# A change to a kernel

A Trainium2 kernel in raw Bass. Each change is traced through the code before it is run; then its result is given, and at the end why.

## The inputs

From the reference program:

~~~python
D_MODEL = 1024
BATCH = 1
SEQ = 256
DEPTH = 1
DEC_BATCH = 1
DEC_SEQ = 256
PAST_LEN = 128
GRID_W = 64
NA_HEADS = 8
NA_HEAD_DIM = 64
NA_WIDTH = NA_HEADS * NA_HEAD_DIM
NA_ROWS = 8
NA_COLS = 16
NA_KEY_COLS = 2 * NA_COLS
SG_WIDTH = 512
SG_GROUPS = 4
SG_GROUP_DIM = SG_WIDTH // SG_GROUPS
SG_CHUNK = 128
CV_WIDTH = 512
CV_KERNEL = 31
IN_WIDTH = 3 * NA_WIDTH + 2 * SG_WIDTH + 2 * CV_WIDTH
SPLIT_POINTS = (NA_WIDTH, 2 * NA_WIDTH, 3 * NA_WIDTH, 3 * NA_WIDTH + SG_WIDTH,
                3 * NA_WIDTH + 2 * SG_WIDTH, 3 * NA_WIDTH + 2 * SG_WIDTH + CV_WIDTH)
N_BRANCH = 3
N_EXPERTS = 16
N_GROUPS = 4
EXPERTS_PER_GROUP = N_EXPERTS // N_GROUPS
TOP_K = 2
EXPERT_FF = 512
ALPHA = (2 * DEPTH) ** 0.25
BETA = (8 * DEPTH) ** -0.25
LN_EPS = 1e-5
NEG_INF = -1e30
kernel_name = "hybrid_na_sgmlp_conv_moe_encoder"
~~~

The reference program's inputs, by name, type and shape:

~~~text
x_prompt: float32 [1, 256, 1024]
x_sample: float32 [1, 256, 1024]
emb_ln_g: float32 [1024]
emb_ln_b: float32 [1024]
w_in: float32 [1, 1024, 3584]
b_in: float32 [1, 3584]
w_gate: float32 [1, 1024, 3072]
b_gate: float32 [1, 3072]
rpb: float32 [1, 8, 15, 31]
w_a_o: float32 [1, 512, 1024]
sg_ln_g: float32 [1, 512]
sg_ln_b: float32 [1, 512]
w_s: float32 [1, 4, 128, 128]
b_s: float32 [1, 4, 128]
w_b_o: float32 [1, 512, 1024]
conv_w: float32 [1, 31, 512]
conv_b: float32 [1, 512]
cv_ln_g: float32 [1, 512]
cv_ln_b: float32 [1, 512]
w_c_o: float32 [1, 512, 1024]
w_o: float32 [1, 1024, 1024]
b_o: float32 [1, 1024]
ln1_g: float32 [1, 1024]
ln1_b: float32 [1, 1024]
w_router: float32 [1024, 16]
b_router: float32 [16]
w_e1: float32 [1, 16, 1024, 512]
w_e3: float32 [1, 16, 1024, 512]
w_e2: float32 [1, 16, 512, 1024]
ln2_g: float32 [1, 1024]
ln2_b: float32 [1, 1024]
~~~

## The kernel

This version passes the check below. Parts that the changes do not touch are left out, as marked.

~~~python
from contextlib import ExitStack
import concourse.bass as bass
from concourse import mybir
P = 128
F32 = mybir.dt.float32
F32R = mybir.dt.float32r
I32 = mybir.dt.int32
ALU = mybir.AluOpType
ACT = mybir.ActivationFunctionType
AX = mybir.AxisListType
D = 1024
DC = D // P
T = 512
TT = T // P
SEQ = 256
W = 512
WC = W // P
# ... lines 18 to 23 left out
SHIFT = (0, -8, -16)
TAPS = 31
HALO = TAPS // 2
EXPERTS = 16
SLOTS = 128
# ... lines 29 to 32 left out
RAW = 6
MORE = 6
RING = RAW + 3 * MORE
SPLIT = 3
M_SPLIT = 4
M_AHEAD = M_SPLIT - 1
# ... lines 39 to 46 stand in the diff
U_MERGE = 28
U_LAST = U_MERGE + 24
U_WO = U_LAST + 12
R_CONV = 2
U_MOE = U_WO + 8
U_OVER = U_MOE + 12 * EXPERTS
class Banks:
    def __init__(self):
        self.used, self.full, self.at = [0] * 8, [0] * 8, {}
    def use(self, name, bank, unit=None):
        self.loop(1, 0, [(name, bank, unit)])
    def loop(self, times, units, uses):
        used, full = list(self.used), list(self.full)
        for name, bank, unit in uses:
# ... lines 61 to 63 left out
        for name, bank, _ in uses:
# ... lines 65 to 67 left out
def plan_banks():
# ... lines 69 to 91 left out
    for r in range(4):
        for n in range(2):
# ... lines 94 to 98 left out
            for d in range(2):
                b.use(("branch", r, n, d), 4 * n + 2 + d, u + 2)
    for r in range(4):
        u = U_LAST + 3 * r
        for d in range(2):
            b.use(("gate", r, 2, d), 4 * (r % 2) + d, u + d)
        for d in range(2):
            b.use(("branch", r, 2, d), 4 * (r % 2) + 2 + d, u + 2)
# ... lines 107 to 117 stand in the diff
def encoder_layer(nc, A, out_prompt, out_sample):
    banks = plan_banks()
    ctx = ExitStack()
    m_used, m_full = list(banks.used), list(banks.full)
    def sem(name):
        return ctx.enter_context(nc.semaphore(name))
# ... lines 124 to 129 left out
    def sb(stack, name, shape, dt=F32):
        return stack.enter_context(nc.sbuf_tensor(name, [P] + shape, dt))
# ... lines 132 to 134 left out
    const = sb(ctx, "const", [C_ALL])
    vec = sb(ctx, "vec", [V_ALL])
# ... lines 137 to 139 left out
    rstd = sb(ctx, "rstd", [TT])
    var_eps = sb(ctx, "var_eps", [TT])
    minus_half = sb(ctx, "minus_half", [TT])
    mu_rstd = sb(ctx, "mu_rstd", [TT])
    overflow = sb(ctx, "overflow", [1], I32)
# ... lines 145 to 147 left out
    ident = const[:, C_IDENT:C_IDENT + P]
    before = const[:, C_BEFORE:C_BEFORE + P]
    iota = const[:, C_IOTA:C_IOTA + P]
    ones = const[:, C_ONES:C_ONES + P]
    token = const[:, C_TOKEN:C_TOKEN + TT]
# ... lines 153 to 163 left out
    bias = sb(early, "bias", [WC, 4, P])
# ... lines 165 to 178 left out
    rows_v = sb(first, "rows_v", [P])
# ... lines 180 to 185 left out
    branch_hi.append(sb(late, "branch2_hi", [WC, T], F32R))
    branch_lo.append(sb(late, "branch2_lo", [WC, T], F32R))
    gate = sb(late, "gate", [2, 2, T])
    part = sb(late, "part", [2, T])
    conv_ln = sb(late, "conv_ln", [3, T])
    late.close()
# ... lines 192 to 197 stand in the diff
    residual = ExitStack()
    ln1_g = sb(residual, "ln1_g", [D])
    ln1_b = sb(residual, "ln1_b", [D])
    b_o = sb(residual, "b_o", [D])
    emb_g = sb(residual, "emb_g", [D])
    emb_b = sb(residual, "emb_b", [D])
# ... lines 204 to 209 stand in the diff
    y_first = sb(tail, "y_first", [TT, D])
    y_second = sb(tail, "y_second", [TT, D])
    tail.close()
# ... lines 213 to 228 stand in the diff
    position = sb(moe, "position", [TT, EXPERTS])
    info = sb(moe, "info", [TT, EXPERTS, 4], F32R)
    gates = sb(moe, "gates", [TT, EXPERTS])
    most = sb(moe, "most", [1])
    onehot = sb(moe, "onehot", [2, TT, SLOTS], F32R)
# ... lines 234 to 236 left out
    slot_none = sb(moe, "slot_none", [1])
    slot_info = sb(moe, "slot_info", [2, 2])
    slot_kept = sb(moe, "slot_kept", [2, 2])
# ... lines 240 to 248 stand in the diff
    h = sb(moe, "h", [FF])
    hT_hi = sb(moe, "hT_hi", [4, SLOTS], F32R)
    hT_lo = sb(moe, "hT_lo", [4, SLOTS], F32R)
    y = sb(moe, "y", [2, D])
    raw_late = sb(moe, "raw_late", [MORE, UNIT])
    psum = [ctx.enter_context(nc.psum_tensor(f"bank{b}", [P, 512], F32)) for b in range(8)]
    const_loaded = sem("const_loaded")
    rows_loaded = sem("rows_loaded")
    w_s_loaded = sem("w_s_loaded")
    x_loaded = [sem(f"x_loaded{t}") for t in range(TT)]
    early_loaded = sem("early_loaded")
    rpb_copied = sem("rpb_copied")
    bias_loaded = sem("bias_loaded")
    raw_loaded = [sem(f"raw_loaded{s}") for s in range(RING)]
# ... lines 263 to 268 left out
    dve_step = sem("dve_step")
# ... lines 270 to 305 left out
    late_loaded = sem("late_loaded")
    ln2_loaded = sem("ln2_loaded")
    normalised = sem("normalised")
# ... lines 309 to 315 stand in the diff
    onehot_ready = sem("onehot_ready")
    token_ready = sem("token_ready")
    rows_ready = sem("rows_ready")
# ... lines 319 to 333 left out
    def bank(name):
        return psum[banks.at[name][0]]
    def filled(name, i=None):
        b, _, full, unit, units, _, more = banks.at[name]
        if unit is None:
            return psum_full[b], nth(full + 1, more, i)
        return unit_used, nth(unit + 1, units, i)
# ... lines 341 to 343 left out
    def drained(name, i=None):
        b, used, _, _, _, more, _ = banks.at[name]
        return psum_free[b], nth(used + 1, more, i)
    def frees(name):
        return psum_free[banks.at[name][0]]
    def fills(name):
        return psum_full[banks.at[name][0]]
# ... lines 351 to 357 left out
    def raw_there(j, per=0, i=None):
# ... lines 359 to 361 left out
        before = U_MOE // RAW if s // MORE == 1 else 0
        if j < U_OVER:
            turn, ring = (j - U_MOE) // RING, RING
        else:
            turn, ring = (U_OVER - U_MOE) // RING + (j - U_OVER) // (RING // 2), RING // 2
        at = s % MORE if s // MORE == 1 else RAW + (s if s < MORE else s - RAW)
# ... lines 368 to 374 left out
    def tokens_of(t):
        return slice(t * P, (t + 1) * P)
# ... lines 377 to 381 left out
    def column(at):
        return vec[:, at:at + 1]
# ... lines 384 to 410 left out
    def _(sp):
# ... lines 412 to 432 left out
        def load_bias(h2, hp, qr):
            for pat, j in ((0, 0), (1, 1), (2, 3)):
                at = (2 * hp + h2) * heads + (7 - qr) * table_row + 15 + SHIFT[pat]
# ... lines 436 to 467 left out
        def load_gates(u, r, n):
            for d in range(2):
                at = n * D + (2 * r + d) * P
# ... lines 471 to 535 left out
    def _(act):
        act.dma_start(const[:], A["consts"]).then_inc(const_loaded, 16)
        for at, n, a in ((V_IN, 28, "b_in"), (V_GATE, 24, "b_gate"), (V_CONVB, 4, "conv_b"),
                         (V_CVG, 4, "cv_ln_g"), (V_CVB, 4, "cv_ln_b")):
            act.dma_start(rows_v[at:at + n, :], A[a][0].rearrange("(r c) -> r c", c=P)).then_inc(rows_loaded, 16)
        for at, a in ((V_EMBG, "emb_ln_g"), (V_EMBB, "emb_ln_b")):
# ... lines 542 to 545 left out
        def cast_hi(j, per=0, i=None):
            act.wait_ge(*raw_there(j, per, i))
            if U_MOE <= j < U_MOE + M_SPLIT:
                act.wait_ge(unit_used, U_MOE)
            elif j >= U_MOE:
                act.wait_ge(unit_used, nth(j - M_SPLIT + 1, per, i))
            elif j >= SPLIT:
                act.wait_ge(unit_used, nth(j - SPLIT + 1, per, i))
            act.copy(hi_slot(j), raw_slot(j)).then_inc(hi_cast, 1)
        for t in range(TT):
            act.wait_ge(rstd_ready, t + 1)
            act.activation(x_in[:, t, :], x_in[:, t, :], ACT.Identity, scale=rstd[:, t:t + 1],
                           bias=mu_rstd[:, t:t + 1]).then_inc(x0_normal, 1)
        act.wait_ge(*drained("vectors"))
        for c in range(DC + 1):
            if c < DC:
# ... lines 562 to 564 left out
                act.activation(conv[:, c % WC, :], bank(("x0T", c))[:], ACT.Identity, scale=column(V_EMBG + c),
                               bias=column(V_EMBB + c)).then_inc(x0T_full, 1)
# ... lines 567 to 571 left out
        def glu(c):
# ... lines 573 to 575 left out
            act.activation(tmp[:, 0, :], bank(("glu_g", c))[:], ACT.Sigmoid,
                           bias=column(V_IN + 24 + c)).then_inc(frees(("glu_g", c)), 1)
        def keys(c):
            act.wait_ge(*filled(("k", c)))
            act.activation(kT[:, c, :], bank(("k", c))[:], ACT.Identity,
                           bias=column(V_IN + 4 + c)).then_inc(frees(("k", c)), 1)
        def queries(c):
            act.wait_ge(*filled(("q", c)))
            for s in range(2):
                tokens = slice(s * SEQ, (s + 1) * SEQ)
# ... lines 586 to 610 left out
        for u in range(U_MERGE + 1):
# ... lines 612 to 632 left out
            if U_USG <= u < U_MERGE:
# ... lines 634 to 637 left out
                act.activation(tmp[:, c % 2, :], bank(("usg", c))[:], ACT.Gelu_apprx_tanh,
                               bias=column(V_IN + 12 + c)).then_inc(frees(("usg", c)), 1)
        def open_gate(r, n, d):
# ... lines 641 to 648 left out
            act.activation(gate[:, n if n < 2 else r % 2, d, :], bank(name)[:], ACT.Sigmoid,
                           bias=column(V_GATE + n * DC + 2 * r + d)).then_inc(frees(name), 1)
# ... lines 651 to 654 left out
        for r in range(4):
            for n in range(2):
# ... lines 657 to 660 left out
                if r == R_CONV + 1 and n == 0:
                    for c in range(WC):
                        act.wait_ge(conv_scaled, c + 1)
                        act.activation(conv[:, c, :], conv[:, c, :], ACT.Silu, bias=column(V_CVB + c),
                                       scale=column(V_CVG + c)).then_inc(conv_silu, 1)
# ... lines 666 to 675 left out
                if r == R_CONV and n == 1:
                    act.wait_ge(*drained("conv_var"))
                    act.activation(conv_rstd, conv_vare, ACT.Sqrt).then_inc(conv_root, 1)
        for r in range(4):
# ... lines 680 to 684 left out
            cast_hi(u + 3)
            open_gate(r, 2, 1)
            cast_hi(u + 4)
# ... lines 688 to 706 stand in the diff
                act.copy(xgT_hi[:, q, 4 * half:4 * half + 4, :],
                         psum[M_XT + half][:].rearrange("p (c n) -> p c n", c=4)).then_inc(xg_hi, 1)
# ... lines 709 to 716 left out
        def scale_y(unit, n, q, half):
            act.wait_ge(unit_used, unit + 1)
            act.wait_ge(rows_ready, n + 1)
            act.activation(y[:, q, half * 512:(half + 1) * 512], psum[M_Y + half][:], ACT.Copy,
                           scale=slot_gate[:, q:q + 1]).then_inc(psum_free[M_Y + half], 1)
# ... lines 722 to 774 left out
        for t in range(TT - 2):
            act.wait_ge(rstd_ready, 10 + t)
            act.activation(x1[:, t, :], x1[:, t, :], ACT.Identity, scale=rstd[:, t:t + 1],
                           bias=mu_rstd[:, t:t + 1]).then_inc(normalised, 1)
    @block.vector
    def _(dve):
        steps = [0, 0, None]
        def step(k=1):
            steps[0] += k
            return steps[0] if steps[2] is None else steps[2] * steps[1] + steps[0]
        def cast_lo(j, per=0, i=None):
            dve.wait_ge(hi_cast, nth(j, per, i))
            dve.tensor_tensor(lo_slot(j), raw_slot(j), hi_slot(j).bitcast(F32),
                              ALU.subtract).then_inc(lo_cast, 1)
# ... lines 789 to 796 left out
        def normalise(x, t, g, b):
            dve.tensor_scalar(x, x, mv[:, t, 0:1], rstd[:, t:t + 1], ALU.subtract, ALU.mult).then_inc(dve_step, 1)
            dve.wait_ge(dve_step, step())
            dve.tensor_tensor(x, x, g, ALU.mult).then_inc(dve_step, 1)
            dve.wait_ge(dve_step, step())
            return dve.tensor_tensor(x, x, b, ALU.add)
# ... lines 803 to 824 left out
        last = {0: 0, 1: 0}
# ... lines 826 to 867 left out
            dve.scalar_tensor_tensor(out=row, in0=bank(("scores", g))[:], scalar=QSCALE,
                                     in1=bias[:, g // 2, :, :].rearrange("p j k -> p (j k)"),
                                     op0=ALU.mult, op1=ALU.add).then_inc(frees(("scores", g)), 1)
# ... lines 871 to 1036 left out
        for r in range(4):
            u = U_LAST + 3 * r
            cast_lo(u + 2)
            if r == 0:
                dve.wait_ge(dve_step, step(0))
# ... lines 1042 to 1047 left out
        def add_mixed(n, t):
            name = ("mixed", n, t)
            dve.wait_ge(*filled(name))
            half = x1[:, t, n * 512:(n + 1) * 512]
            dve.tensor_tensor(half, half, bank(name)[:], ALU.add).then_inc(frees(name), 1)
            dve.wait_ge(*drained(name))
# ... lines 1054 to 1064 stand in the diff
                dve.wait_ge(x0_reloaded, 16 * TT)
                dve.wait_ge(residual_loaded, 16 * 3)
                dve.scalar_tensor_tensor(out=b_o[:], in0=emb_b[:], scalar=ALPHA, in1=b_o[:], op0=ALU.mult,
                                         op1=ALU.add).then_inc(dve_step, 1)
                for t in range(TT):
                    dve.scalar_tensor_tensor(out=x1[:, t, :], in0=x1[:, t, :], scalar=ALPHA, in1=emb_g[:],
                                             op0=ALU.mult, op1=ALU.mult).then_inc(dve_step, 1)
                step(TT + 1)
            if u == U_WO + 5:
                dve.wait_ge(dve_step, step(0))
                for t in range(TT):
                    dve.tensor_tensor(x1[:, t, :], x1[:, t, :], b_o[:], ALU.add).then_inc(dve_step, 1)
# ... lines 1077 to 1158 stand in the diff
            slot = slot.unsqueeze(2) if isinstance(e, int) else slot
            dve.scalar_tensor_tensor(out=onehot[:, q], in0=slot.to_broadcast([P, TT, SLOTS]), scalar=float(b * SLOTS),
                                     in1=iota.unsqueeze(1).to_broadcast([P, TT, SLOTS]),
                                     op0=ALU.subtract, op1=ALU.is_equal).then_inc(onehot_ready, 1)
        def slot_tokens(n, q, gathers, lists=None, keep=True):
# ... lines 1164 to 1168 left out
            if keep:
                dve.tensor_copy(slot_kept[:, q, :], slot_info[:, q, :]).then_inc(dve_step, 1)
                dve.wait_ge(dve_step, step())
            dve.tensor_scalar(slot_none[:], psum[M_INFO][:, 1:2], 0.0, 65536.0, ALU.is_equal, ALU.mult).then_inc(
# ... lines 1173 to 1186 left out
        def split_xg(n, q):
            for half in range(2):
                dve.wait_ge(xg_hi, n * 2 + (half + 1))
                part_of = (slice(None), q, slice(4 * half, 4 * half + 4))
                dve.tensor_tensor(xgT_lo[part_of], psum[M_XT + half][:].rearrange("p (c n) -> p c n", c=4),
                                  xgT_hi[part_of].bitcast(F32), ALU.subtract).then_inc(psum_free[M_XT + half], 1)
        def gate_h(unit, n):
            dve.wait_ge(unit_used, unit + 1)
            dve.wait_ge(*m_drained(M_H1, n))
            dve.tensor_tensor(h[:], h_silu[:], psum[M_H3][:], ALU.mult).then_inc(psum_free[M_H3], 1)
        def split_hT(n):
            dve.wait_ge(hT_hi_done, n + 1)
            dve.tensor_tensor(hT_lo[:].rearrange("p c n -> p (c n)"), psum[M_HT][:],
# ... lines 1200 to 1208 stand in the diff
            cast_lo(u)
        slot_tokens(2, 0, 1)
        def expert(n, q, j, scatters, more=True, per=0, i=None):
            last = isinstance(n, int) and n == EXPERTS - 1
# ... lines 1213 to 1268 left out
        for t in range(TT):
# ... lines 1270 to 1280 left out
            if t >= 2:
                dve.wait_ge(ln2_loaded, 32)
                dve.scalar_tensor_tensor(out=row, in0=row, scalar=mv[:, t, 0:1], in1=ln2_g[:], op0=ALU.subtract,
                                         op1=ALU.mult).then_inc(last_centred, 1)
                dve.wait_ge(scaled, TT + t - 1)
                dve.tensor_tensor(x1[:, t - 2, :], x1[:, t - 2, :], ln2_b[:], ALU.add).then_inc(out_ready, 1)
        for t in (TT - 2, TT - 1):
            dve.wait_ge(last_centred, t - TT + 3)
            dve.wait_ge(rstd_ready, 10 + t)
            dve.scalar_tensor_tensor(out=x1[:, t, :], in0=x1[:, t, :], scalar=rstd[:, t:t + 1], in1=ln2_b[:],
                                     op0=ALU.mult, op1=ALU.add).then_inc(out_ready, 1)
    @block.gpsimd
    def _(pool):
        pool.dma_start(rpb_dram, A["rpb"][0].rearrange("h r c -> (h r c)").partition_broadcast(QCOLS)).then_inc(
            rpb_copied, 16)
        pool.memset(minus_half[:], -0.5).then_inc(pool_step, 1)
        pool.memset(conv_in[:], 0.0).then_inc(halo_zero, 1)
        pool.wait_ge(pool_step, 1)
        def root(n, t):
            pool.wait_ge(var_ready, (0, 2 * TT, 3 * TT)[n] + t + 1)
            pool.tensor_tensor(rstd[:, t:t + 1], var_eps[:, t:t + 1], minus_half[:, t:t + 1], ALU.pow).then_inc(
                pool_step, 1)
            pool.wait_ge(pool_step, n * TT + t + (3 if n == 2 else 2))
            pool.tensor_scalar(mu_rstd[:, t:t + 1], mv[:, t, 0:1], rstd[:, t:t + 1], -1.0, ALU.mult,
                               ALU.mult).then_inc(rstd_ready, 1)
        for t in range(TT):
            root(0, t)
        pool.wait_ge(*drained("vectors"))
# ... lines 1309 to 1311 left out
        pool.dma_start(sg_g[:], A["sg_ln_g"][0].partition_broadcast(P)).then_inc(early_loaded, 16)
        pool.dma_start(sg_b[:], A["sg_ln_b"][0].partition_broadcast(P)).then_inc(early_loaded, 16)
        pool.dma_start(b_s[:].rearrange("p g t -> p (g t)"),
                       A["b_s"][0].rearrange("g t -> (g t)").partition_broadcast(P)).then_inc(early_loaded, 16)
        pool.wait_ge(var_ready, 2 * TT)
        pool.tensor_tensor(rstd[:], var_eps[:], minus_half[:], ALU.pow).then_inc(rstd_ready, 1)
        pool.wait_ge(unit_used, U_WO - 1)
        for t in range(TT):
            pool.dma_start(x1[:, t, :], x0_dram[tokens_of(t), :]).then_inc(x0_reloaded, 16)
        pool.dma_start(b_o[:], A["b_o"][0].partition_broadcast(P)).then_inc(residual_loaded, 16)
        pool.dma_start(emb_g[:], A["emb_ln_g"].partition_broadcast(P)).then_inc(residual_loaded, 16)
        pool.wait_ge(unit_used, U_WO)
        pool.dma_start(emb_b[:], A["emb_ln_b"].partition_broadcast(P)).then_inc(residual_loaded, 16)
        pool.wait_ge(unit_used, U_WO + 3)
# ... lines 1326 to 1336 stand in the diff
            pool.indirect_dma_start(out=xg[:, q, :], out_offset=None, in_=x1_dram,
                                    in_offset=bass.IndirectOffsetOnAxis(ap=slot_token[:, q:q + 1], axis=0),
                                    bounds_check=T - 1, oob_is_err=False).then_inc(gathered[q], 16)
        def scatter(n, q):
            for half in range(2):
                pool.wait_ge(*m_drained(M_Y + half, n))
                pool.sem_inc(pool_go, 1)
            pool.wait_ge(rows_ready, n + 1)
            pool.sem_inc(pool_go, 1)
# ... lines 1346 to 1354 stand in the diff
        gather(2, 0)
        with pool.Fori(0, 6) as i:
# ... lines 1357 to 1365 left out
        for dst, a in ((ln2_g, "ln2_g"), (ln2_b, "ln2_b")):
            pool.dma_start(dst[:], A[a][0].partition_broadcast(P)).then_inc(ln2_loaded, 16)
        scatter(14, 0)
        pool.wait_ge(y_stored[0], 16 * EXPERTS // 2)
# ... lines 1370 to 1372 left out
        pool.wait_ge(flag_ready, 1)
        with pool.register("over_pool") as reg:
            pool.reg_load(reg, overflow[0:1, 0:1])
            with pool.If(pool.snap(reg) > 0):
# ... lines 1377 to 1381 left out
                pool.wait_ge(y_stored[0], 16 * (EXPERTS // 2 + 3 * EXPERTS))
            with pool.Else():
                pool.wait_ge(y_stored[0], 16 * EXPERTS // 2)
        pool.wait_ge(y_stored[1], 16 * EXPERTS // 2)
        pool.sem_inc(all_stored, 1)
        pool.wait_ge(ln2_loaded, 32)
# ... lines 1388 to 1394 stand in the diff
        def open_bank(name, i=None):
            if banks.at[name][1]:
                pe.wait_ge(*empty(name, i))
        def turn(name, tile, n=4):
            open_bank(name)
            for k in range(n):
                o = pe.transpose(bank(name)[:, k * P:(k + 1) * P], tile(k), ident)
            o.then_inc(fills(name), 1)
# ... lines 1403 to 1406 left out
        def features(j, outs, x_hi, x_lo, per=0, i=None):
# ... lines 1408 to 1410 left out
            for d, name in enumerate(outs):
                open_bank(name, i)
                cols = slice(d * P, (d + 1) * P)
# ... lines 1414 to 1417 left out
        def tokens(j, k, last, outs, x_hi, x_lo, choose, per=0, i=None):
# ... lines 1419 to 1425 left out
        def scores(g):
# ... lines 1427 to 1437 left out
        def attend(g):
# ... lines 1439 to 1444 left out
            o.then_inc(fills(("attended", g)), 1)
# ... lines 1446 to 1448 left out
        def turn_x0(t, chunks):
            pe.wait_ge(x0_normal, t + 1)
            for c in chunks:
                name = ("x0T", c)
                if t == 0:
                    open_bank(name)
                o = pe.transpose(bank(name)[:, tokens_of(t)], x_in[:, t, c * P:(c + 1) * P], ident)
                if t == TT - 1:
                    o.then_inc(fills(name), 1)
        for t in range(2):
            turn_x0(t, range(DC - 1))
        pe.wait_ge(rows_loaded, 16 * 8)
        pe.transpose(bank("vectors")[:, 0:V_ALL], rows_v[0:V_ALL, :], ident[0:V_ALL, 0:V_ALL])
        pe.transpose(bank("vectors")[:, V_ALL:V_ALL + TAPS * WC], rows_c[0:TAPS * WC, :],
                     ident[0:TAPS * WC, 0:TAPS * WC]).then_inc(fills("vectors"), 1)
        for t in range(2, TT):
            turn_x0(t, range(DC - 1))
        for t in range(TT):
            turn_x0(t, [DC - 1])
        def first_units(u, chunks):
# ... lines 1469 to 1473 left out
            for c in chunks:
                pe.wait_ge(*drained(("x0T", c)))
# ... lines 1476 to 1548 left out
        for n in range(2):
            for t in range(TT):
                open_bank(("mixed", n, t))
            for k in range(1 if n else 4):
# ... lines 1553 to 1559 stand in the diff
                pe.wait_ge(lo_cast, j + 1)
                hi, lo = unit_of(hi_slot(j), 512), unit_of(lo_slot(j), 512)
                for c in range(2):
                    o = three(bank(name)[:], in_row(mT_hi[:, 2 * k + c, :], t), in_row(mT_lo[:, 2 * k + c, :], t),
                              hi[:, c, :], lo[:, c, :], False, k == 3 and c == 1)
            if t < TT - 1:
# ... lines 1566 to 1597 stand in the diff
            pe.wait_ge(*m_empty(M_INFO, n))
            for t in range(TT):
                row = info[:, t, e, :] if isinstance(e, int) else info[:, t, bass.ds(e, 1), :].rearrange(
# ... lines 1601 to 1603 left out
        def turn_xg(n, q, gathers):
            pe.wait_ge(gathered[q], gathers * 16 + 16)
            for half in range(2):
                pe.wait_ge(*m_empty(M_XT + half, n))
# ... lines 1608 to 1610 left out
                o.then_inc(psum_full[M_XT + half], 1)
# ... lines 1612 to 1681 left out
_INS = ["x_prompt", "x_sample", "emb_ln_g", "emb_ln_b", "w_in", "b_in", "w_gate", "b_gate", "rpb", "w_a_o",
        "sg_ln_g", "sg_ln_b", "w_s", "b_s", "w_b_o", "conv_w", "conv_b", "cv_ln_g", "cv_ln_b", "w_c_o", "w_o", "b_o",
        "ln1_g", "ln1_b", "w_router", "b_router", "w_e1", "w_e3", "w_e2", "ln2_g", "ln2_b"]
def constants():
    import numpy as np
    c = np.zeros((P, C_ALL), np.float32)
# ... lines 1688 to 1697 stand in the diff
        key = WINDOW[j] + np.arange(KCOLS)
        inside = (key >= start[:, None]) & (key < start[:, None] + QCOLS)
        c[:, C_MASK + KCOLS * pat:C_MASK + KCOLS * (pat + 1)] = np.where(inside, 0, -1e30)
    return c
def kernel(**inputs):
# ... lines 1703 to 1712 left out
    outs = [nc.dram_tensor(f"out_{i}_dram", (1, SEQ, D), F32, kind="ExternalOutput").ap() for i in range(2)]
# ... lines 1714 to 1716 left out
~~~

## The check

Each version is built for the chip and then run in the instruction-level simulator with its race detector on. The run must end, and the outputs must be finite and agree with the reference within bounds. A version can fail by a data race, a semaphore race, a deadlock, NaN or inf, wrong values, a read of memory that it has not written, or a refusal by the build. The simulator fills memory that was never written with NaN and refuses most reads of bytes that still belong to an earlier tile.

## Change 1, to the kernel above

~~~diff
--- before.py
+++ after.py
@@ -39,8 +39,7 @@
 UNIT = 1024
 C_IDENT, C_BEFORE, C_IOTA, C_ONES = 0, 128, 256, 384
 C_TOKEN = 512
-C_HIGHER = 516
-C_MASK = 532
+C_MASK = 516
 C_ALL = C_MASK + 3 * KCOLS
 V_IN, V_GATE, V_CONVB, V_CVG, V_CVB, V_EMBG, V_EMBB, V_ALL = 0, 28, 52, 56, 60, 64, 72, 80
 U_GLU, U_V, U_VSG, U_QK, U_USG = 0, 8, 12, 16, 24
@@ -107,11 +106,11 @@
     for n in range(2):
         for t in range(TT):
             b.use(("mixed", n, t), 4 * n + t, U_WO + 4 * n + 3 if n == 0 or t == TT - 1 else None)
+    b.use("router_bias", 3)
     for t in range(TT):
         for h in range(2):
             b.use(("x1T", t, h), 2 * t + h)
     b.use("router", 0)
-    b.use("r_s", 2)
     b.use("position", 1)
     return b
 M_H1, M_H3, M_Y, M_XT, M_HT, M_INFO = 0, 1, 2, 4, 6, 7
@@ -192,6 +191,7 @@
     lower = ExitStack()
     mT_hi_too = sb(lower, "mT_hi_span", [DC, T], F32R)
     merged = sb(lower, "merged", [DC, T])
+    x1T = sb(lower, "x1T", [DC, T])
     lower.close()
     mix.close()
     x1 = sb(ctx, "x1", [TT, D])
@@ -204,6 +204,9 @@
     residual.close()
     moe = ExitStack()
     raw_rows = sb(moe, "raw_rows", [MORE, UNIT])
+    normal = ExitStack()
+    x1n = sb(normal, "x1n", [2, D])
+    normal.close()
     ln2_g = sb(moe, "ln2_g", [D])
     ln2_b = sb(moe, "ln2_b", [D])
     tail = ExitStack()
@@ -213,16 +216,22 @@
     raw_more = sb(moe, "raw_more", [MORE, UNIT])
     w_router = sb(moe, "w_router_in", [DC, EXPERTS])
     b_router = sb(moe, "b_router_in", [EXPERTS])
-    scoresT = sb(moe, "scoresT", [T])
+    ln1_col = sb(moe, "ln1_col", [2, DC])
+    w_routed = sb(moe, "w_routed", [DC, EXPERTS])
+    router_row = sb(moe, "router_row", [EXPERTS])
+    before_r = sb(moe, "before_r", [P], F32R)
+    ones_r = sb(moe, "ones_r", [P], F32R)
     r_s = sb(moe, "r_s", [TT, 4, 4])
     r_sb = sb(moe, "r_sb", [TT, 4, 4])
-    r_ge = sb(moe, "r_ge", [TT, 4, 4])
+    r_beats = sb(moe, "r_beats", [TT * 4, 16])
     r_rank = sb(moe, "r_rank", [TT, 4, 4])
-    r_sel = sb(moe, "r_sel", [TT + 1, 4, 4])
+    r_sel = sb(moe, "r_sel", [TT + 1, 4, 4], F32R)
     r_tmp = sb(moe, "r_tmp", [TT, 4, 4])
     r_kth = sb(moe, "r_kth", [TT, 4, 4])
+    r_top = sb(moe, "r_top", [TT, 4, 4])
+    token_one = sb(moe, "token_one", [TT])
     g_sum = sb(moe, "g_sum", [TT, 4])
-    g_ge = sb(moe, "g_ge", [TT, 4])
+    g_beats = sb(moe, "g_beats", [TT, 16])
     g_rank = sb(moe, "g_rank", [TT, 4])
     w_sum = sb(moe, "w_sum", [TT])
     w_inv = sb(moe, "w_inv", [TT])
@@ -240,9 +249,6 @@
     w_hi_more = sb(moe, "w_hi_more", [M_SPLIT - SPLIT, UNIT], F32R)
     w_lo_more = sb(moe, "w_lo_more", [M_SPLIT - SPLIT, UNIT], F32R)
     xg = sb(moe, "xg", [2, D])
-    routing = ExitStack()
-    x1T = sb(routing, "x1T", [DC, T])
-    routing.close()
     xgT_hi = sb(moe, "xgT_hi", [2, DC, SLOTS], F32R)
     xgT_lo = sb(moe, "xgT_lo", [2, DC, SLOTS], F32R)
     h_silu = sb(moe, "h_silu", [FF])
@@ -309,7 +315,7 @@
     scaled = sem("scaled")
     x1_ready = [sem(f"x1_ready{t}") for t in range(TT)]
     x1_stored = sem("x1_stored")
-    scores_turned = sem("scores_turned")
+    router_scaled = sem("router_scaled")
     selected = sem("selected")
     routed = sem("routed")
     flag_ready = sem("flag_ready")
@@ -688,19 +694,36 @@
         merged_hi_rows(3)
         for u in range(U_WO + 2, U_MOE):
             cast_hi(u)
-        for t in range(TT):
+        def normalise(t):
             act.wait_ge(rstd_ready, 6 + t)
-            act.activation(x1[:, t, :], x1[:, t, :], ACT.Identity, scale=rstd[:, t:t + 1],
-                           bias=mu_rstd[:, t:t + 1]).then_inc(normalised, 1)
-        for t in range(TT):
+            if t >= 2:
+                act.wait_ge(*filled(("x1T", t - 2, 1)))
+                act.wait_ge(scaled, t - 1)
+            for half in range(2):
+                cols = slice(half * 512, (half + 1) * 512)
+                act.activation(x1n[:, t % 2, cols], x1[:, t, cols], ACT.Identity, scale=rstd[:, t:t + 1],
+                               bias=mu_rstd[:, t:t + 1]).then_inc(normalised, 1)
+        def copy_x1T(t):
             for half in range(2):
                 name = ("x1T", t, half)
                 act.wait_ge(*filled(name))
                 act.copy(x1T[:, 4 * half:4 * half + 4, tokens_of(t)],
                          bank(name)[:].rearrange("p (c n) -> p c n", c=4)).then_inc(frees(name), 1)
-            cast_hi(U_MOE + t)
+        normalise(0)
+        normalise(1)
+        copy_x1T(0)
+        normalise(2)
+        copy_x1T(1)
+        normalise(3)
+        cast_hi(U_MOE)
+        copy_x1T(2)
+        cast_hi(U_MOE + 1)
+        copy_x1T(3)
         act.wait_ge(*filled("router"))
-        act.activation(scoresT[0:EXPERTS, :], bank("router")[0:EXPERTS, :], ACT.Sigmoid).then_inc(frees("router"), 1)
+        act.activation(r_s[:].rearrange("p t g e -> p (t g e)"), bank("router")[:, 0:TT * EXPERTS],
+                       ACT.Sigmoid).then_inc(frees("router"), 1)
+        cast_hi(U_MOE + 2)
+        cast_hi(U_MOE + 3)
         def split_xg(n, q):
             for half in range(2):
                 act.wait_ge(*m_filled(M_XT + half, n))
@@ -1054,11 +1077,10 @@
             dve.bn_stats(stats[:, t, n, :], half).then_inc(dve_step, 1)
             step()
         def scale_x1(t):
-            dve.wait_ge(normalised, t + 1)
-            dve.tensor_tensor(x1[:, t, :], x1[:, t, :], ln1_g[:], ALU.mult).then_inc(scaled, 1)
-            if t % 2:
-                dve.wait_ge(scaled, t + 1)
-                dve.tensor_tensor(x1[:, t, :], x1[:, t, :], ln1_b[:], ALU.add).then_inc(x1_ready[t], 1)
+            dve.wait_ge(normalised, 2 * t + 2)
+            dve.tensor_tensor(x1[:, t, :], x1n[:, t % 2, :], ln1_g[:], ALU.mult).then_inc(scaled, 1)
+            dve.wait_ge(scaled, t + 1)
+            dve.tensor_tensor(x1[:, t, :], x1[:, t, :], ln1_b[:], ALU.add).then_inc(x1_ready[t], 1)
         for u in range(U_WO + 2, U_MOE):
             cast_lo(u)
             if u == U_WO + 4:
@@ -1077,82 +1099,88 @@
                 dve.wait_ge(dve_step, step(TT))
         for t in range(TT):
             add_mixed(0, t)
-        dve.wait_ge(late_loaded, 16 * 4)
+        dve.wait_ge(late_loaded, 16 * 6)
+        dve.tensor_tensor(w_routed[:], w_router[:], ln1_col[:, 0, :].unsqueeze(2).to_broadcast([P, DC, EXPERTS]),
+                          ALU.mult).then_inc(router_scaled, 1)
+        dve.tensor_copy(before_r[:], before).then_inc(router_scaled, 1)
+        dve.tensor_copy(ones_r[:], ones).then_inc(router_scaled, 1)
         for t in range(TT):
             add_mixed(1, t)
             dve.wait_ge(dve_step, step(0))
             dve.bn_aggr(mv[:, t, :], stats[:, t, :, :].rearrange("p k s -> p (k s)")).then_inc(dve_step, 1)
             dve.wait_ge(dve_step, step())
             dve.tensor_scalar(var_eps[:, t:t + 1], mv[:, t, 1:2], EPS, None, ALU.add).then_inc(var_ready, 1)
+            if t == 1:
+                dve.wait_ge(*filled("router_bias"))
+                dve.tensor_copy(router_row[0:1, :], bank("router_bias")[0:1, 0:EXPERTS]).then_inc(
+                    frees("router_bias"), 1)
             if t:
                 scale_x1(t - 1)
         scale_x1(TT - 1)
-        def tt(out, a, b, op):
-            dve.tensor_tensor(out, a, b, op).then_inc(dve_step, 1)
-            dve.wait_ge(dve_step, step())
-        def ranks(rank, ge, value):
+        def per_tile(row16):
+            return row16.rearrange("p (g e) -> p g e", g=4).unsqueeze(1).to_broadcast([P, TT, 4, 4])
+        def ranks(rank, beats, value):
             for d in range(1, 4):
                 k = 4 - d
-                tt(ge[..., 0:k], value[..., 0:k], value[..., d:4], ALU.is_ge)
-                tt(rank[..., d:4], rank[..., d:4], ge[..., 0:k], ALU.add)
-                tt(rank[..., 0:k], rank[..., 0:k], ge[..., 0:k], ALU.subtract)
-        def per_tile(row16):
-            return row16.rearrange("p (g e) -> p g e", g=4).unsqueeze(1).to_broadcast([P, TT, 4, 4])
-        for t in range(TT):
-            cast_lo(U_MOE + t)
-        dve.memset(r_sel[:, TT, :, :], 0.0).then_inc(dve_step, 1)
-        dve.tensor_copy(r_rank[:], per_tile(const[:, C_HIGHER:C_HIGHER + EXPERTS])).then_inc(dve_step, 1)
-        dve.tensor_copy(g_rank[:], const[:, C_HIGHER:C_HIGHER + 4].unsqueeze(1).to_broadcast([P, TT, 4])).then_inc(
-            dve_step, 1)
-        dve.wait_ge(dve_step, step(3))
-        dve.wait_ge(*filled("r_s"))
-        dve.tensor_copy(r_s[:].rearrange("p t g e -> p (t g e)"), bank("r_s")[:, 0:TT * EXPERTS]).then_inc(
-            frees("r_s"), 1)
-        dve.wait_ge(*drained("r_s"))
-        tt(r_sb[:], r_s[:], per_tile(b_router[:]), ALU.add)
-        ranks(r_rank[:], r_ge[:], r_sb[:])
-        sel = r_sel[:, 0:TT]
-        dve.tensor_scalar(sel, r_rank[:], 2.0, None, ALU.is_lt).then_inc(dve_step, 1)
+                over = 5 * (k - 1) + 1
+                dve.tensor_tensor(beats[:, :, 4 * d:4 * d + over:5], value[:, :, 0:k], value[:, :, d:4],
+                                  ALU.is_ge).then_inc(dve_step, 1)
+                dve.tensor_tensor(beats[:, :, d:d + over:5], value[:, :, d:4], value[:, :, 0:k],
+                                  ALU.is_gt).then_inc(dve_step, 1)
+            dve.wait_ge(dve_step, step(6))
+            dve.tensor_reduce(rank, beats.rearrange("p m (i j) -> p m i j", j=4), AX.X, ALU.add).then_inc(
+                dve_step, 1)
+            dve.wait_ge(dve_step, step())
+        cast_lo(U_MOE)
+        by_expert = [TT, EXPERTS]
+        tokens = token.unsqueeze(2).to_broadcast([P] + by_expert)
+        dve.memset(r_beats[:], 0.0).then_inc(dve_step, 1)
+        dve.memset(g_beats[:], 0.0).then_inc(dve_step, 1)
+        dve.memset(r_kth[..., 0:1], 0.0).then_inc(dve_step, 1)
+        dve.tensor_scalar(r_sel[:, TT].rearrange("p g e -> p (g e)"), ident[:, 0:EXPERTS], 0.0, None,
+                          ALU.mult).then_inc(dve_step, 1)
+        dve.tensor_scalar(token_one[:], token, 1.0, None, ALU.add).then_inc(dve_step, 1)
+        dve.tensor_copy(info[..., 0], tokens).then_inc(dve_step, 1)
+        cast_lo(U_MOE + 1)
+        dve.wait_ge(dve_step, step(6))
+        dve.wait_ge(*drained("router"))
+        dve.tensor_tensor(r_sb[:], r_s[:], per_tile(b_router[:]), ALU.add).then_inc(dve_step, 1)
         dve.wait_ge(dve_step, step())
-        tt(r_tmp[:], r_sb[:], sel, ALU.mult)
+        ranks(r_rank[:].rearrange("p t g e -> p (t g) e"), r_beats[:], r_sb[:].rearrange("p t g e -> p (t g) e"))
+        dve.scalar_tensor_tensor(out=r_tmp[:], in0=r_rank[:], scalar=2.0, in1=r_sb[:], op0=ALU.is_lt,
+                                 op1=ALU.mult).then_inc(dve_step, 1)
+        dve.tensor_scalar(r_top[:], r_rank[:], 2.0, None, ALU.is_lt).then_inc(dve_step, 1)
+        dve.wait_ge(dve_step, step(2))
         dve.tensor_reduce(g_sum[:], r_tmp[:], AX.X, ALU.add).then_inc(dve_step, 1)
         dve.wait_ge(dve_step, step())
-        ranks(g_rank[:], g_ge[:], g_sum[:])
-        dve.tensor_scalar(g_rank[:], g_rank[:], 1.0, None, ALU.is_lt).then_inc(dve_step, 1)
-        dve.wait_ge(dve_step, step())
-        dve.tensor_tensor(sel, sel, g_rank[:].unsqueeze(3).to_broadcast([P, TT, 4, 4]),
-                          ALU.mult).then_inc(selected, 1)
+        ranks(g_rank[:], g_beats[:], g_sum[:])
+        sel = r_sel[:, 0:TT]
+        dve.scalar_tensor_tensor(out=sel, in0=g_rank[:].unsqueeze(3).to_broadcast([P, TT, 4, 4]), scalar=1.0,
+                                 in1=r_top[:], op0=ALU.is_lt, op1=ALU.mult).then_inc(selected, 1)
         dve.wait_ge(selected, 1)
-        tt(r_tmp[:], r_s[:], sel, ALU.mult)
+        sel = sel.bitcast(F32)
+        dve.tensor_tensor(r_tmp[:], r_s[:], sel, ALU.mult).then_inc(dve_step, 1)
+        dve.tensor_copy(r_kth[..., 1:2], sel[..., 0:1]).then_inc(dve_step, 1)
+        dve.wait_ge(dve_step, step(2))
         dve.tensor_reduce(w_sum[:], r_tmp[:].rearrange("p t g e -> p t (g e)"), AX.X, ALU.add).then_inc(dve_step, 1)
-        dve.wait_ge(dve_step, step())
+        dve.tensor_tensor(r_kth[..., 2:3], r_kth[..., 1:2], sel[..., 1:2], ALU.add).then_inc(dve_step, 1)
+        dve.wait_ge(dve_step, step(2))
         dve.reciprocal(w_inv[:], w_sum[:]).then_inc(dve_step, 1)
-        dve.memset(r_kth[..., 0:1], 0.0).then_inc(dve_step, 1)
-        dve.tensor_copy(r_kth[..., 1:2], sel[..., 0:1]).then_inc(dve_step, 1)
-        dve.wait_ge(dve_step, step(3))
-        tt(r_kth[..., 2:3], r_kth[..., 1:2], sel[..., 1:2], ALU.add)
-        tt(r_kth[..., 3:4], r_kth[..., 2:3], sel[..., 2:3], ALU.add)
-        by_expert = [TT, EXPERTS]
-        flat_kth = r_kth[:].rearrange("p t g e -> p t (g e)")
-        tokens = token.unsqueeze(2).to_broadcast([P] + by_expert)
-        dve.tensor_copy(info[..., 0], tokens).then_inc(dve_step, 1)
+        dve.tensor_tensor(r_kth[..., 3:4], r_kth[..., 2:3], sel[..., 2:3], ALU.add).then_inc(dve_step, 1)
+        dve.wait_ge(dve_step, step(2))
         dve.tensor_tensor(gates[:], r_tmp[:].rearrange("p t g e -> p t (g e)"),
                           w_inv[:].unsqueeze(2).to_broadcast([P] + by_expert), ALU.mult).then_inc(dve_step, 1)
-        dve.tensor_scalar(position[:], flat_kth, float(T), 1.0, ALU.mult, ALU.add).then_inc(dve_step, 1)
-        dve.wait_ge(dve_step, step(3))
+        dve.scalar_tensor_tensor(out=info[..., 1], in0=r_kth[:].rearrange("p t g e -> p t (g e)"), scalar=float(T),
+                                 in1=token_one[:].unsqueeze(2).to_broadcast([P] + by_expert), op0=ALU.mult,
+                                 op1=ALU.add).then_inc(dve_step, 1)
+        dve.wait_ge(dve_step, step(2))
         dve.tensor_copy(info[..., 2], gates[:]).then_inc(dve_step, 1)
-        tt(info[..., 1], position[:], tokens, ALU.add)
+        dve.wait_ge(*filled("position"))
+        dve.scalar_tensor_tensor(out=position[:], in0=bank("position")[:, 0:64].rearrange("p (t e) -> p t e", t=TT),
+                                 scalar=1.0, in1=sel.rearrange("p t g e -> p t (g e)"), op0=ALU.add,
+                                 op1=ALU.mult).then_inc(routed, 1)
         dve.wait_ge(dve_step, step())
-        tt(info[..., 3], gates[:], info[..., 2].bitcast(F32), ALU.subtract)
-        dve.wait_ge(*filled("position"))
-        flat_sel = sel.rearrange("p t g e -> p t (g e)")
-        dve.tensor_reduce(most[:], bank("position")[:, 64:80], AX.X, ALU.max).then_inc(dve_step, 1)
-        dve.scalar_tensor_tensor(out=position[:], in0=bank("position")[:, 0:64].rearrange("p (t e) -> p t e", t=TT),
-                                 scalar=1.0, in1=flat_sel, op0=ALU.add, op1=ALU.mult).then_inc(frees("position"), 1)
-        dve.wait_ge(dve_step, step())
-        dve.wait_ge(*drained("position"))
-        dve.tensor_scalar(overflow[:], most[:], float(SLOTS), None, ALU.is_gt).then_inc(flag_ready, 1)
-        dve.tensor_scalar(position[:], position[:], -1.0, None, ALU.add).then_inc(routed, 1)
+        dve.tensor_tensor(info[..., 3], gates[:], info[..., 2].bitcast(F32), ALU.subtract).then_inc(dve_step, 1)
         dve.wait_ge(routed, 1)
         def make_onehot(e, q, b=0):
             slot = position[:, :, e if isinstance(e, int) else bass.ds(e, 1)]
@@ -1200,9 +1228,15 @@
                               hT_hi[:].rearrange("p c n -> p (c n)").bitcast(F32),
                               ALU.subtract).then_inc(psum_free[M_HT], 1)
         make_onehot(0, 0)
+        dve.wait_ge(dve_step, step())
         make_onehot(1, 1)
         slot_tokens(0, 0, None, keep=False)
+        dve.tensor_reduce(most[:], bank("position")[:, 64:80], AX.X, ALU.max).then_inc(frees("position"), 1)
         slot_tokens(1, 1, None, keep=False)
+        dve.wait_ge(*drained("position"))
+        dve.tensor_scalar(overflow[:], most[:], float(SLOTS), None, ALU.is_gt).then_inc(flag_ready, 1)
+        cast_lo(U_MOE + 2)
+        cast_lo(U_MOE + 3)
         make_onehot(2, 0)
         split_xg(0, 0)
         for u in range(U_MOE + TT, U_MOE + 4 + M_AHEAD):
@@ -1326,11 +1360,10 @@
         for dst, a in ((ln1_g, A["ln1_g"][0]), (ln1_b, A["ln1_b"][0]), (b_router, A["b_router"])):
             pool.dma_start(dst[:], a.partition_broadcast(P)).then_inc(late_loaded, 16)
         pool.dma_start(w_router[:], A["w_router"].rearrange("(c p) e -> p c e", p=P)).then_inc(late_loaded, 16)
+        for k, a in enumerate(("ln1_g", "ln1_b")):
+            pool.dma_start(ln1_col[:, k, :], A[a][0].rearrange("(c p) -> p c", p=P)).then_inc(late_loaded, 16)
         for t in range(TT):
             root(1, t)
-            if t % 2:
-                pool.wait_ge(scaled, t)
-                pool.tensor_tensor(x1[:, t - 1, :], x1[:, t - 1, :], ln1_b[:], ALU.add).then_inc(x1_ready[t - 1], 1)
         def gather(n, q):
             pool.wait_ge(token_ready, n + 1)
             pool.sem_inc(pool_go, 1)
@@ -1346,9 +1379,9 @@
             pool.indirect_dma_start(out=y_dram, out_offset=bass.IndirectOffsetOnAxis(ap=slot_row[:, q:q + 1], axis=0),
                                     in_=y[:, q, :], in_offset=None, bounds_check=2 * T - 1,
                                     oob_is_err=False).then_inc(y_stored[q], 16)
+        pool.wait_ge(x1_stored, 16 * TT)
         pool.memset(xg[:], 0.0).then_inc(pool_step, 1)
         pool.wait_ge(pool_step, 2 * TT + 2)
-        pool.wait_ge(x1_stored, 16 * TT)
         gather(0, 0)
         gather(1, 1)
         pool.wait_ge(*m_filled(M_XT + 1, 0))
@@ -1388,7 +1421,7 @@
         for t in range(TT):
             root(2, t)
             if 1 <= t < TT - 1:
-                pool.wait_ge(normalised, TT + t)
+                pool.wait_ge(normalised, 2 * TT + t)
                 pool.tensor_tensor(x1[:, t - 1, :], x1[:, t - 1, :], ln2_g[:], ALU.mult).then_inc(scaled, 1)
     @block.tensor
     def _(pe):
@@ -1553,7 +1586,7 @@
                 pe.wait_ge(merged_lo, 2 * k + 2)
                 tokens(U_WO + 4 * n + k, k, k == 3, [bank(("mixed", n, t))[:] for t in range(TT)], mT_hi, mT_lo,
                        in_row)
-        for t in range(TT):
+        def mix_out(t):
             name = ("mixed", 1, t)
             for k in range(1, 4):
                 j = U_WO + 4 + k
@@ -1566,32 +1599,50 @@
                 o.then_inc(fills(name), 1)
             else:
                 o.then_inc(unit_used, 3)
-        pe.wait_ge(late_loaded, 16 * 4)
-        for t in range(TT + 1):
-            if t < TT:
-                pe.wait_ge(x1_ready[t], 1)
-                for half in range(2):
-                    turn(("x1T", t, half), lambda k: x1[:, t, (4 * half + k) * P:(4 * half + k + 1) * P])
-            if t:
-                for half in range(2):
-                    pe.wait_ge(*drained(("x1T", t - 1, half)))
-                for c in range(DC):
-                    o = pe.matmul(bank("router")[0:EXPERTS, tokens_of(t - 1)], w_router[:, c, :],
-                                  x1T[:, c, tokens_of(t - 1)], start=c == 0, stop=c == DC - 1)
-        o.then_inc(fills("router"), 1)
-        pe.wait_ge(*drained("router"))
-        open_bank("r_s")
-        for t in range(TT):
-            o = pe.transpose(bank("r_s")[:, t * EXPERTS:(t + 1) * EXPERTS], scoresT[0:EXPERTS, tokens_of(t)],
-                             ident[0:EXPERTS, 0:EXPERTS])
-        o.then_inc(fills("r_s"), 1)
+        def router_bias():
+            pe.wait_ge(late_loaded, 16 * 6)
+            open_bank("router_bias")
+            for c in range(DC):
+                o = pe.matmul(bank("router_bias")[0:1, 0:EXPERTS], ln1_col[:, 1, c:c + 1], w_router[:, c, :],
+                              start=c == 0, stop=c == DC - 1)
+            o.then_inc(fills("router_bias"), 1)
+        def turn_x1(t):
+            for half in range(2):
+                pe.wait_ge(normalised, 2 * t + half + 1)
+                turn(("x1T", t, half), lambda k: x1n[:, t % 2, (4 * half + k) * P:(4 * half + k + 1) * P])
+        def route(t):
+            if t == 0:
+                open_bank("router")
+                pe.wait_ge(router_scaled, 3)
+                pe.wait_ge(*drained("router_bias"))
+            scores = bank("router")[:, t * EXPERTS:(t + 1) * EXPERTS]
+            pe.matmul(scores, ones[0:1, :], router_row[0:1, :], start=True, stop=False)
+            for half in range(2):
+                pe.wait_ge(*drained(("x1T", t, half)))
+                for c in range(4 * half, 4 * half + 4):
+                    o = pe.matmul(scores, x1T[:, c, tokens_of(t)], w_routed[:, c, :], start=False, stop=c == DC - 1)
+            if t == TT - 1:
+                o.then_inc(fills("router"), 1)
+        mix_out(0)
+        mix_out(1)
+        router_bias()
+        mix_out(2)
+        turn_x1(0)
+        mix_out(3)
+        turn_x1(1)
+        route(0)
+        turn_x1(2)
+        route(1)
+        turn_x1(3)
+        route(2)
+        route(3)
         pe.wait_ge(selected, 1)
         open_bank("position")
         sel = r_sel[:].rearrange("p t g e -> p (t g e)")
-        pe.matmul(bank("position")[:, 0:80], before, sel, start=True, stop=False)
+        pe.matmul(bank("position")[:, 0:80], before_r[:], sel, start=True, stop=False)
         for k in range(1, TT + 1):
             at = EXPERTS * k
-            o = pe.matmul(bank("position")[:, at:80], ones, sel[:, 0:80 - at], start=False, stop=k == TT)
+            o = pe.matmul(bank("position")[:, at:80], ones_r[:], sel[:, 0:80 - at], start=False, stop=k == TT)
         o.then_inc(fills("position"), 1)
         def slots(n, e, q):
             pe.wait_ge(onehot_ready, n + 1)
@@ -1688,10 +1739,9 @@
     p = np.arange(P)
     c[:, C_IDENT:C_IDENT + P] = np.eye(P)
     c[:, C_BEFORE:C_BEFORE + P] = p[:, None] < p[None, :]
-    c[:, C_IOTA:C_IOTA + P] = p
+    c[:, C_IOTA:C_IOTA + P] = p + 1
     c[:, C_ONES:C_ONES + P] = 1
     c[:, C_TOKEN:C_TOKEN + TT] = p[:, None] + P * np.arange(TT)
-    c[:, C_HIGHER:C_HIGHER + EXPERTS] = 3 - np.arange(EXPERTS) % 4
     for pat, j in ((0, 0), (1, 1), (2, 3)):
         query = QCOLS * j + p % QCOLS
         start = np.clip(query - QCOLS // 2, 0, GRID - QCOLS)
~~~

### Trace

1. Hunks in order.
- `C_HIGHER` goes, so `C_MASK` is 516.
- Bank plan: `router_bias` is added on bank 3 and `r_s` leaves bank 2.
- `x1T` moves to `lower`. `x1n` [2, D] is laid under `ln2_g`/`ln2_b`.
- Small buffers come and go; `r_sel` becomes F32R.
- `scores_turned` becomes `router_scaled`.
- ACT: two half normalisations per tile into `x1n`, interleaved with `copy_x1T`; a sigmoid straight into `r_s`; four casts reordered.
- DVE: `scale_x1` reads `x1n`; `w_routed`, `before_r`, `ones_r` and `router_row` appear; ranks go through a `beats` table; `position` is 1-based; `most` and `overflow` come later.
- Pool: two column loads, the `ln1_b` adds dropped, the `xg` memset moved, a `normalised` threshold changed.
- PE: `mix_out`, `router_bias`, `turn_x1`, `route`.
- `iota` becomes p + 1.

2. Bank order. Does the plan match PE issue? Bank 3 gives mixed(0,3), router_bias, x1T(1,1). PE runs `router_bias` after `mix_out(1)` and `turn_x1(1)` after `mix_out(3)`, which is the same order. Bank 0 gives mixed(0,0), x1T(0,0), router; `route(0)` opens it after `turn_x1(0)`. Bank 1 gives x1T(0,1), position. Banks 4 to 7 give mixed(1,t), then x1T(2) and x1T(3). The order agrees in all eight.

3. Accumulation in bank 0. Each `route(t)` writes columns 16t to 16t+15 and starts with `start=True`. The Trainium skill's PSUM page says a first matmul clears written bits over the whole bank, not data. Group 0 is finished before group 1 starts, and the turns between them use other banks. The finished columns keep their sums.

4. Router algebra. The bias row is the sum of `ln1_b` times `w_router`, from `ln1_col[:, 1, c:c+1]` with K=128 and M=1. The score is `ones[0:1,:]` times that row plus `x1n` times (`ln1_g` times `w_router`). This equals the old x1 times `w_router`, already token-major, so the old transposes are not needed.

5. Can this order deadlock? PE `turn_x1(0)` needs `normalised` 1 and 2, from rstd 6, from mixed(1,0), which `mix_out(0)` filled. `router_bias` needs bank 3 drained by add_mixed(0,3). At t=1 DVE waits for router_bias, issued straight after `mix_out(1)`. ACT `normalise(2)` needs x1T(0,1) filled and `scaled` 1; DVE issues scale_x1(0) at t=1. `normalise(3)` needs `scaled` 2 at t=2 and rstd 9 after `mix_out(3)`, with x1T(1,1) filled by `turn_x1(1)`. PE `route(0)` needs copy_x1T(0), which ACT placed before normalise(2). `turn_x1(3)` needs `normalised` 8, before copy_x1T(2) on ACT. No cycle arises.

6. `x1n` slot reuse. Tile 2 overwrites slot 0 after PE's second half turn and `scaled >= 1`, so both readers are done. DVE writes `x1[:, t]` only after `normalised` 2t+2, so both ACT reads are past. The `ln2` loads into these bytes come much later on the pool queue.

7. Casts. `cast_hi(U_MOE-1)` waits for unit_used U_WO+5, which is reached before `mix_out`, so it does not depend on the +3. `cast_hi(U_MOE)` waits for U_MOE, given by `mix_out(3)`, already ahead of it. DVE takes casts in number order, so `lo_cast` counts hold. The SP waits behind the loads are left out and unchanged.

8. Ranks. For d=1, k=3, `over` is 11: `4:15:5` is 4, 9, 14, meaning row i+1, column i; `1:12:5` is 1, 6, 11, meaning row i, column i+1. For d=3, `12:13:5` and `3:4:5` are single elements. Lower index wins ties by `is_ge`, the later one needs `is_gt`; the same tie rule as the old 3−i start. Diagonals are zero by memset. The six-step wait before the first rank covers six increments: two memsets, `r_kth`, `r_sel`, `token_one`, `info[...,0]`. Inside `ranks` there are again six, then one.

9. Positions. `position` is (count+1)·sel, so a chosen expert has 1 up and an unchosen one 0. `iota` is 1 to 128, so 0 never matches; with b=1, an unchosen value is −128 and never matches. `info[...,1]` is 512·kth + token + 1, the old value. Other uses of `iota` in left-out lines are not visible.

10. Is `info[..., 3]` finished when PE runs slot 0? DVE issues it, then `make_onehot(0, 0)`, and only then waits for its step. PE waits for `onehot_ready` 1. The write precedes the one-hot on the same strict FIFO, whose counted increments (`lo_cast`, awaited one by one with successors in flight) already rest on in-order completion. The one-hot itself does not read `info`. This closes on that order; the skill's warning concerns a same-engine reader following directly.

11. `position` bank. The first reader increments `routed`, awaited; the second, `most`, frees the bank; the overflow flag waits on `drained("position")`. Bank 1's next writer waits for that free through `m_used`. `slot_tokens(0)` and `(1)` need PE slots only, not the bank.

12. F32R operands. `before_r` and `ones_r` are written by DVE and ordered by `router_scaled` 3. Zeros, ones and small counts are exact. `r_sel[:, TT]` is written by `tensor_scalar` before `selected`.

13. Counts. `late_loaded` is 3+1+2 = 6 loads, awaited as 16·6 on both engines. The final pool wait is 2·TT + t, and `normalised` reaches 8 before the tail. `pool_step` before the gather is 1+8+1 = 10 = 2·TT+2. The two column loads move 4-byte runs: slow but legal by the DMA page.

14. Removed waits. Pool lost `wait_ge(scaled, t)`, which had held back the `xg` memset. It now stands after `x1_stored`, which needs x1_ready[3], hence all mixing done. `x1_ready[t]` now has one writer, DVE.

15. Placement of `x1T`. It lies 32 KiB above the base of `lower`; x1, `raw_rows`, `x1n` and `raw_more` are placed from the base after `mix.close()`. Does it touch bytes written while routing runs? The members of `mix` are left out, so the offset cannot be formed. `x1_stored` does not cover copy_x1T(3), so an overlap with `xg`, `info` or a ring slot would race; no printed line shows one.

16. Arithmetic, counts, banks and order all close. The riskiest access is `x1T` in its new place, followed by the `x1n` reuse, closed by `act.wait_ge(*filled(("x1T", t - 2, 1)))` and `act.wait_ge(scaled, t - 1)`. The forecast is a pass, with a layout race as the remaining doubt.

Verdict before the run: it passes the check (chance of passing: 66 in 100).

### Result

The version was refused by the build.

~~~text
ValueError: Your last dimension for in_ln1_g_dram ap.ap=[[1, 128], [128, 8]] isn't contiguous! This results in O(n) DMAs for 1 element each. Fix or silence with `dma_start(..., allow_slow_non_contiguous=True)` or `with nc.allow_non_contiguous_dma(reason=...)`, which add [1, 1] padding
  line 1764, in kernel: encoder_layer(nc, args, *outs)
  line 1326, in encoder_layer: @block.gpsimd
  line 1364, in _: pool.dma_start(ln1_col[:, k, :], A[a][0].rearrange("(c p) -> p c", p=P)).then_inc(late_loaded, 16)
~~~

## Trying a fix

The build refuses `pool.dma_start(ln1_col[:, k, :], ...)`. The rearranged source is `[[1, 128], [128, 8]]`: the last dimension takes 8 elements at a step of 128, so every run is one 4-byte element. Change 1 added this load; step 13 wrongly called it legal. The loop holds both such loads, of `ln1_g` and `ln1_b`. The other added shapes are on-chip, and `w_router` keeps `e` contiguous.

This repair is to supply element 128c+p on partition p without that gather. `ln1_g` and `ln1_b` already hold whole rows on every partition, so their product with `ident`, summed over each 128 columns, is exact. `x1n` can hold the products until ACT fills it. `late_loaded` returns to 4 loads, and PE must wait for the DVE's columns before `router_bias`.

~~~diff
--- before.py
+++ after.py
@@ -1100,5 +1100,13 @@
         for t in range(TT):
             add_mixed(0, t)
-        dve.wait_ge(late_loaded, 16 * 6)
+        dve.wait_ge(late_loaded, 16 * 4)
+        for k, row_of in enumerate((ln1_g, ln1_b)):
+            dve.tensor_tensor(x1n[:, k, :].rearrange("p (c q) -> p c q", q=P),
+                              row_of[:].rearrange("p (c q) -> p c q", q=P),
+                              ident.unsqueeze(1).to_broadcast([P, DC, P]), ALU.mult).then_inc(dve_step, 1)
+        dve.wait_ge(dve_step, step(2))
+        dve.tensor_reduce(ln1_col[:], x1n[:].rearrange("p k (c q) -> p k c q", q=P), AX.X, ALU.add).then_inc(
+            dve_step, 1)
+        dve.wait_ge(dve_step, step())
         dve.tensor_tensor(w_routed[:], w_router[:], ln1_col[:, 0, :].unsqueeze(2).to_broadcast([P, DC, EXPERTS]),
                           ALU.mult).then_inc(router_scaled, 1)
@@ -1361,6 +1369,4 @@
             pool.dma_start(dst[:], a.partition_broadcast(P)).then_inc(late_loaded, 16)
         pool.dma_start(w_router[:], A["w_router"].rearrange("(c p) e -> p c e", p=P)).then_inc(late_loaded, 16)
-        for k, a in enumerate(("ln1_g", "ln1_b")):
-            pool.dma_start(ln1_col[:, k, :], A[a][0].rearrange("(c p) -> p c", p=P)).then_inc(late_loaded, 16)
         for t in range(TT):
             root(1, t)
@@ -1601,5 +1607,6 @@
                 o.then_inc(unit_used, 3)
         def router_bias():
-            pe.wait_ge(late_loaded, 16 * 6)
+            pe.wait_ge(late_loaded, 16 * 4)
+            pe.wait_ge(router_scaled, 3)
             open_bank("router_bias")
             for c in range(DC):
~~~

No strided load remains. The reduction is awaited before `w_routed`, whose `router_scaled` increments reach PE; ACT's first write of `x1n` follows a later `var_ready`. The DVE reaches these increments before it waits for `router_bias`, so no cycle arises. Three `dve_step` increments are counted by `step`. The scratch write touches `x1n` somewhat earlier than before, over unprinted layout. The placement of `x1T` and faults hidden behind the build refusal weigh more. Chance of passing: 66 in 100.

The patched version passed the check.

The run confirms that the refusal is gone and that the version builds and passes in the simulator; it was not run on a chip. The patch cures the fault for the check, with no opt-out flag. It gives up the column loads by DMA for three more DVE instructions, and `router_bias` now also waits for `before_r` and `ones_r`; the wait added there, not tested alone, could be for `router_scaled` 1. That `x1n` was free so early rested on unprinted layout; the run showed no clash. The columns could also come from PE, turned from contiguous rows as `rows_v` is.

## Why change 1 failed

The rule is the builder's, known from the message: in a raw Bass kernel like this one, a strided last dimension of a `dma_start` access pattern, such as the 8 elements at a step of 128 here, is refused unless the call, or an `allow_non_contiguous_dma` block around it, opts out. The Trainium skill's DMA page describes a strided last dimension as one descriptor per element and advises rearranging it. It states a cost there, so the refusal itself comes from the message. Before the change nothing on the chip needed these two vectors as columns: they were only broadcast to all partitions, row by row, with a contiguous last dimension.

On a chip. The build refuses this version, so no program exists and nothing reaches a chip.

The trace in hindsight. Step 13 saw the 4-byte runs and took a cost described on the DMA page as permission: "slow but legal by the DMA page." A cost on the chip does not decide what the builder accepts.

The printed code gave a sign. The kernel before the change loads `b_in`, `conv_b` and others as `"(r c) -> r c"` rows and turns them on PE with `pe.transpose(bank("vectors")[:, 0:V_ALL], ...)`, though a column load would have been shorter.

Step 1 listed "two column loads" without writing out their steps. Step 16 then ranked the `x1T` placement as the main doubt. Step 15 named no proven fault, and the patched version keeps that placement and passes the check.

To carry over. When a change to a raw Bass kernel adds a `dma_start` on a rearranged or strided access pattern, write out its [step, count] pairs: a last dimension of several elements whose step is above 1, such as that of `"(c p) -> p c"`, is refused by this builder unless the call or a block around it opts out.
